# A change to a kernel

A Trainium2 kernel in raw Bass. Each change is traced through the code before it is run; then its result is given, and at the end why.

## The inputs

From the reference program:

~~~python
D_MODEL = 1024
BATCH = 1
SEQ = 2048
DEPTH = 1
N_MIXERS = 2
NORM_EPS = 1e-6
GLA_HEADS = 4
GLA_DK = D_MODEL // 2
GLA_DV = D_MODEL
GLA_DK_HEAD = GLA_DK // GLA_HEADS
GLA_DV_HEAD = GLA_DV // GLA_HEADS
GLA_RANK = 16
GLA_TAU = 16.0
GLA_CHUNK = 64
GLA_IN = 2 * GLA_DK + GLA_DV + GLA_RANK + GLA_DV
DSW_HEADS = 16
DSW_HEAD_DIM = D_MODEL // DSW_HEADS
DSW_WIDTH = DSW_HEADS * DSW_HEAD_DIM
DSW_GROUPS = ((128, 1), (512, 4), (2048, 16))
N_GROUPS = len(DSW_GROUPS)
DSW_IN = N_GROUPS * 3 * DSW_WIDTH + DSW_WIDTH
REL_BUCKETS = 32
REL_MAX_DIST = 2048
D_MIX = D_MODEL
M_HEADS = 4
M_DH = 96
M_W = M_HEADS * M_DH
M_CHUNK = 64
M_CONV = 4
A_HEADS = 6
A_KV = 2
A_DH = 64
A_W = A_HEADS * A_DH
A_KVW = A_KV * A_DH
WINDOW = 128
S_HEADS = 4
S_DH = 64
S_W = S_HEADS * S_DH
S_BLOCK = 128
EPS = 1e-6
SPLITS = (M_W, M_W, M_HEADS, M_HEADS, M_W,
          A_W, A_KVW, A_KVW, A_W,
          S_W, S_W, S_W, S_W)
N_IN = int(sum(SPLITS))
_drawn_inputs = setup_inputs
def setup_inputs(seed=0):
    out = dict(first_inputs(seed))
    for name, value in second_inputs(seed + 1).items():
        if name != "x":
            out[name + "_2"] = value
    return out
def setup_inputs(seed=0):
    import zlib
    import numpy as np
    out = dict(_drawn_inputs(seed))
    spreads = {}
    factors = {'g_post_2': 4.102,
     'm_conv_b_2': 6.072,
     'm_b_i_2': 64.0,
     'm_b_f_2': 24.224,
     'm_norm_g_2': 5.266,
     'm_skip_2': 8.0,
     'a_sinks_2': 25.303}
    for name, (base, spread) in spreads.items():
        noise = np.random.default_rng([zlib.crc32(name.encode()), seed]).standard_normal(out[name].shape)
        drawn = base * np.exp(spread * noise) if base else spread * noise
        out[name] = __import__('jax').numpy.asarray(drawn.astype(out[name].dtype))
    for name, factor in factors.items():
        out[name] = (out[name] * factor).astype(out[name].dtype)
    return out
~~~

## The kernel

This version passes the check below. Parts that the changes do not touch are left out, as marked.

~~~python
from contextlib import ExitStack
import concourse.bass as bass
from concourse import mybir
ALU = mybir.AluOpType
ACT = mybir.ActivationFunctionType
AX = mybir.AxisListType
F32 = mybir.dt.float32
BF16 = mybir.dt.bfloat16
U32 = mybir.dt.uint32
P = 128
S = 2048
D = 1024
T = 128
NT = S // T
KB = D // P
EPS = 1e-6
# ... lines 17 to 20 left out
CH = 64
# ... lines 22 to 24 left out
GA = 32
# ... lines 26 to 28 left out
    def __init__(self, eng, sem, base):
        self.eng, self.sem, self.base, self.n = eng, sem, base, 0
# ... lines 31 to 34 left out
def phase_semaphores(nc, ctx, prefix):
    held = []
    def sem(name):
        held.append(nc.alloc_semaphore(prefix + name))
        return held[-1]
# ... lines 40 to 44 left out
def gla_phase(nc, x, c, ada_w, ada_b, ada_b_cols, norm_g, w_in, w_alpha, b_alpha, norm_h, w_out, final_g, x1,
              w_all, h_hi, h_lo, mod, all_in, w_2, c_2_row, w_mod_t, b_mod_2, g_pre_2, w2_hi, w2_lo):
    with ExitStack() as ctx:
        def sb(name, shape, dt=F32):
            return ctx.enter_context(nc.sbuf_tensor("g_" + name, shape, dt))
        sem = phase_semaphores(nc, ctx, "g_")
# ... lines 51 to 54 left out
        wo_hi, wo_lo = wo_hl[:, 0], wo_hl[:, 1]
# ... lines 56 to 62 left out
        used = [0]
        def carve(n):
            at = used[0]
            used[0] += n
            assert used[0] <= NS * GIN
            return arena[:, at:at + n]
# ... lines 69 to 92 left out
        cols = sb("cols", [P, 200])
# ... lines 94 to 104 left out
        bal_col, eps_col, one_col = cols[:, 64:68], cols[:, 68:69], cols[:, 69:70]
# ... lines 106 to 112 left out
        O, KV = [O0, O1], [KV0, KV1]
# ... lines 114 to 122 left out
        q_in = [sem(f"q_in{n}") for n in range(KB)]
        ring_in = [sem(f"ring_in{n}") for n in range(8)]
        x_in = [sem(f"x_in{n}") for n in range(2)]
# ... lines 126 to 146 left out
        def slot(j):
            return piece[:, j % 2 * W2P:(j % 2 + 1) * W2P]
# ... lines 149 to 160 left out
            def wait(name, v):
                if not (isinstance(v, int) and v <= 0):
                    sp.wait_ge(s[name], v)
# ... lines 164 to 309 left out
            def wait(name, v):
                if not (isinstance(v, int) and v <= 0):
                    act.wait_ge(s[name], v)
# ... lines 313 to 469 left out
        def _(dve):
            def wait(name, v):
                if not (isinstance(v, int) and v <= 0):
                    dve.wait_ge(s[name], v)
# ... lines 474 to 653 left out
            def gate_sums(half):
                for g in range(half * KB, (half + 1) * KB):
                    kb, _, at = gate_item(g)
                    dve.wait_ge(ring_in[at], 16 * gate_turn(g))
# ... lines 658 to 706 left out
        def _(pe):
            def wait(name, v):
                if not (isinstance(v, int) and v <= 0):
                    pe.wait_ge(s[name], v)
# ... lines 711 to 724 left out
            pe.wait_ge(s["consts_ready"], 1)
# ... lines 726 to 730 left out
            def sum_modulation():
                for n in range(16):
                    pe.wait_ge(s["mod_acc"], KB * (n // 8 + 1))
                    ins = pe.matmul(KV0[:, n:n + 1], acc[:, n * P:(n + 1) * P], ones[:, 0:1], start=(n == 0), stop=(n == 15),
                                    skip_group_check=True)
# ... lines 736 to 769 left out
            def low_rank():
                cs = slice(A0, A0 + GA)
                for half in range(2):
                    for l, r in ((wi_hi, h_hi), (wi_hi, h_lo), (wi_lo, h_hi)):
                        for j in range(4):
                            kb = 4 * half + j
                            ins = pe.matmul(A[j * GA:(j + 1) * GA, 0:T], l[:, kb, cs], r[:, kb, :],
                                            start=(half == 0 and l is wi_hi and r is h_hi), stop=(half == 1 and l is wi_lo),
                                            skip_group_check=True, tile_position=(0, j * GA))
                ins.then_inc(s["glr_done"], 1)
            def tile(i, par, first=False, last=False):
# ... lines 781 to 820 left out
                for h in range(GH):
                    keys, queries = slice(h * T, h * T + CH), slice(h * T + CH, (h + 1) * T)
# ... lines 823 to 862 left out
MH, MD = 4, 96
MW = MH * MD
MB = MW // P
PIECES = [(h, b) for h in range(MH) for b in range(h * MD // P, ((h + 1) * MD - 1) // P + 1)]
TAPS = 4
AH, AKV, AD = 6, 2, 64
AG = AH // AKV
AW = AH * AD
WINDOW = 128
SH, SD = 4, 64
SW = SH * SD
FROW = 32
PARTS = [("i", MH), ("pad", FROW - MH), ("f", MH), ("u", MW), ("mz", MW), ("aq", AW), ("ak", AKV * AD), ("mv", MW),
         ("av", AKV * AD), ("az", AW), ("sq", SW), ("sk", SW), ("sz", SW), ("sv", SW)]
C0 = {n: sum(w for _, w in PARTS[:k]) for k, (n, _) in enumerate(PARTS)}
NIN = sum(w for _, w in PARTS)
W2_GROUPS = (C0["mz"], MW, AW + AKV * AD, MW + AKV * AD, AW, 2 * SW, 2 * SW)
assert sum(W2_GROUPS) == NIN
W2 = NIN + D + FROW - MH
# ... lines 882 to 885 left out
N_SIDE = N_W2 + N_MOD
assert N_SIDE == PER_TILE * (NT - 2)
# ... lines 888 to 894 stand in the diff
        w_hi, w_lo = (w_all[:, n * KB * NIN:(n + 1) * KB * NIN].rearrange("p (k n) -> p k n", k=KB) for n in range(2))
        SIZE = 23800
        arena = sb("arena", [P, SIZE])
        used = [0]
        def carve(n, dt=F32):
            at = used[0]
            used[0] += n if dt == F32 else n // 2
            assert used[0] <= SIZE, used[0]
            v = arena[:, at:used[0]]
            return v if dt == F32 else v.bitcast(dt)
# ... lines 905 to 908 left out
        u_sb = carve3(MB, T + TAPS - 1)
        cv, ec, cu, skc = (carve3(MB, T) for _ in range(4))
        ct = ec
        va, vw = carve3(MH, MD + 1), carve3(MH, MD + 1)
        qT, kT, k_tok = carve3(MH, T), carve3(MH, T), carve3(MH, MD)
        dx = carve3(MH, T)
# ... lines 915 to 921 stand in the diff
        av = carve(AKV * AD)
        av_hl = carve(2 * 3 * AKV * AD, BF16).rearrange("p (v s n) -> p v s n", v=2, s=3)
        sc = carve3(AH, 2 * T)
        ya = carve(AG * T)
        ya_hl = carve(2 * AG * T, BF16).rearrange("p (s n) -> p s n", s=2)
        sqk, sv = carve(2 * SW), carve(SW)
        sqk_hl = carve(4 * SW, BF16).rearrange("p (s n) -> p s n", s=2)
        rows = carve(10 * T)[0:MH, :].rearrange("p (n t) -> p n t", n=10)
# ... lines 930 to 943 left out
        cols = sb("cols", [P, 176])
        at = [0]
# ... lines 946 to 950 left out
        eps_col, one_col, floor_col, ssx, lnx, rsx = (col(1) for _ in range(6))
# ... lines 952 to 968 left out
        sem = phase_semaphores(nc, ctx, "m_")
        s = {n: sem(n) for n in names}
        x_in = [sem(f"x_in{n}") for n in range(2)]
# ... lines 972 to 980 left out
            def wait(name, v):
                if not (isinstance(v, int) and v <= 0):
                    eng.wait_ge(s[name], v)
# ... lines 984 to 988 left out
        def _(sp):
# ... lines 990 to 992 left out
            for n, (h, b) in enumerate(PIECES):
                at, end = max(h * MD, b * P), min((h + 1) * MD, (b + 1) * P)
                for dst, src in ((wq_sb, wq), (wk_sb, wk)):
                    small.append((dst[at - b * P:end - b * P, n, :], src[h, at - h * MD:end - h * MD, :]))
            assert len(small) == SMALL
# ... lines 998 to 1007 stand in the diff
            def tile(i, par, half, first, last):
                if not last:
                    wait("xn_done", i)
                    sp.dma_start(xs[:, 1 - par, :], x1[(i + 1) * T:(i + 2) * T, :]).then_inc(x_in[1 - par], 16)
                if first:
                    sp.dma_start(gate_d.rearrange("(b p) -> p b", p=P), mod[:, 16:24], allow_slow_non_contiguous=True)\
# ... lines 1014 to 1017 left out
                for g in range(2):
                    ps = slice(g * SD, (g + 1) * SD)
                    for v in range(2):
                        dst = sq_d[bass.ds(i * SD, SD), :].rearrange("r (v b g t) -> r v b g t", v=2, b=2, g=2)
                        sp.dma_start(dst[:, v, :, g, :], sqk_hl[ps, v, 0:SW].rearrange("p (b t) -> p b t", b=2))\
                          .then_inc(s["sq_out"], 16)
                        dst = sk_d[bass.ds(i * P + v * SD, SD), :].rearrange("r (b g t) -> r b g t", b=2, g=2)
                        sp.dma_start(dst[:, :, g, :], sqk_hl[ps, v, SW:2 * SW].rearrange("p (b t) -> p b t", b=2))\
                          .then_inc(s["sk_out"], 16)
                if not first:
# ... lines 1028 to 1039 stand in the diff
            sp.wait_ge(s["gate_out"], 16)
        @block.gpsimd
        def _(pool):
            wait = waiter(pool)
            n_pre = [0]
            def pre(ins):
                n_pre[0] += 1
                ins.then_inc(s["pool_pre"], 1)
                pool.wait_ge(s["pool_pre"], n_pre[0])
# ... lines 1049 to 1055 left out
            pre(pool.affine_select(out=ident[:], in_=ident[:], compare_op=ALU.not_equal, fill=1.0, base=0,
                                   pattern=[[-1, P]], channel_multiplier=1))
# ... lines 1058 to 1060 left out
            pre(pool.affine_select(out=sel_f[:], in_=sel_f[:], compare_op=ALU.not_equal, fill=1.0, base=0,
                                   pattern=[[-1, MH], [0, P]], channel_multiplier=1))
# ... lines 1063 to 1065 left out
            pre(pool.affine_select(out=maskneg[:], in_=maskneg[:], compare_op=ALU.is_ge, fill=MASKED, base=0,
                                   pattern=[[1, T]], channel_multiplier=-1))
            for v in (u_sb, C_st[0], m_0):
                pool.memset(v, 0.0)
            pool.memset(va[:, :, MD:MD + 1], 1.0).then_inc(s["consts_ready"], 1)
            pool.wait_ge(s["consts_ready"], 1)
# ... lines 1072 to 1075 left out
            pre(pool.affine_select(out=bias, in_=bias, compare_op=ALU.is_ge, fill=MASKED, base=WINDOW,
                                   pattern=[[0, AH], [-1, 2 * T]], channel_multiplier=1))
            pool.affine_select(out=bias, in_=bias, compare_op=ALU.is_ge, fill=MASKED, base=-1,
                               pattern=[[0, AH], [1, 2 * T]], channel_multiplier=-1).then_inc(s["bias_ready"], 1)
            pool.wait_ge(s["consts_in"], 16 * SMALL)
# ... lines 1081 to 1087 left out
            def split_ym(i):
                pool.wait_ge(s["ym_done"], i + 1)
                wait("ym_out", 16 * i)
                pool.tensor_tensor(ym_hl[:, 0], ym, wide1(T), ALU.mult).then_inc(s["ym_split"], 1)
                pool.wait_ge(s["ym_split"], 2 * i + 1)
                pool.tensor_tensor(ym_hl[:, 1], ym, ym_hl[:, 0], ALU.subtract).then_inc(s["ym_split"], 1)
            def split_ya(i):
                pool.wait_ge(s["ya_done"], i + 1)
                wait("ya_out", 16 * i)
                pool.tensor_tensor(ya_hl[:, 0], ya, ones[:].broadcast_to([P, AG * T]), ALU.mult).then_inc(s["ya_split"], 1)
                pool.wait_ge(s["ya_split"], 2 * i + 1)
                pool.tensor_tensor(ya_hl[:, 1], ya, ya_hl[:, 0], ALU.subtract).then_inc(s["ya_split"], 1)
            def tile(i, par, half, first, last):
# ... lines 1101 to 1119 left out
                slot = i % 3
# ... lines 1121 to 1123 left out
                pool.tensor_tensor(av_hl[:, 1, slot, :], av, av_hl[:, 0, slot, :], ALU.subtract).then_inc(s["av_lo"], 1)
# ... lines 1125 to 1129 left out
                pool.tensor_tensor(sqk_hl[:, 0], sqk, ones[:].broadcast_to([P, 2 * SW]), ALU.mult)\
                    .then_inc(s["sqk_split"], 1)
                pool.wait_ge(s["sqk_split"], 2 * i + 1)
# ... lines 1133 to 1138 stand in the diff
        @block.scalar
        def _(act):
            wait = waiter(act)
            act.preload_act_table_set("natural_log_exp_and_others")
            def x_stats(i, par, half, link):
                act.wait_ge(x_in[par], 16 * (half + par))
# ... lines 1145 to 1167 left out
            def weights(i, first):
                act.wait_ge(s["max_done"], i + 1)
                act.activation(es, es, ACT.Exp)
                for n in range(AH):
                    at = sc[:, n, T if first else 0:2 * T]
                    ins = act.activation(at, at, ACT.Exp, bias=ngm[:, n:n + 1], accum_out=sm[:, n:n + 1])
                ins.then_inc(s["p_done"], 1)
            def tile(i, par, half, first, last):
# ... lines 1176 to 1182 left out
                act.activation(ft, ft, ACT.Ln, bias=one_col[0:MH]).then_inc(s["gate_abs"], 1)
                wait("silu_done", i)
                wait("sz_out", 16 * (i - 1) if not first else 0)
# ... lines 1186 to 1223 left out
                act.activation(sqk[:, 0:SW], G1[:, 0:SW], ACT.Copy, scale=SD ** -0.5).then_inc(s["sqk_copied"], 1)
                act.activation(sqk[:, SW:2 * SW], G1[:, SW:2 * SW], ACT.Copy).then_inc(s["sqk_copied"], 1)
# ... lines 1226 to 1235 left out
                wait("sv_out", 16 * i)
                act.activation(sv, G1[:, 0:SW], ACT.Copy).then_inc(s["sv_copied"], 1)
# ... lines 1238 to 1245 left out
            act.wait_ge(s["consts_ready"], 1)
            all_tiles(tile)
        @block.vector
        def _(dve):
# ... lines 1250 to 1290 left out
            def p_low(i):
                for n, bank in enumerate(turned_banks(i)):
                    dve.wait_ge(s["p_hi"], 3 * i + n + 1)
                    k0 = 1 if i == 0 else 0
                    hi, lo = (pT_hl[:, v, 4 * n:4 * n + 4, :].rearrange("p (h k) t -> p h k t", k=2)[:, :, k0:2] for v in range(2))
                    dve.tensor_tensor(lo, bank[:].rearrange("p (h k t) -> p h k t", h=2, k=2)[:, :, k0:2], hi, ALU.subtract)\
                       .then_inc(s["p_lo"], 1)
            def window_out(i, par):
# ... lines 1299 to 1301 left out
                dve.tensor_tensor(ya, B6[:, 0:AG * T], z_sb[par][:, 384:768], ALU.mult).then_inc(s["ya_done"], 1)
# ... lines 1303 to 1414 left out
            dve.wait_ge(s["consts_ready"], 1)
            dve.wait_ge(s["consts_in"], 16 * SMALL)
# ... lines 1417 to 1421 left out
        def _(pe):
# ... lines 1423 to 1443 left out
            pe.wait_ge(s["consts_ready"], 1)
# ... lines 1445 to 1465 left out
            def p_times_v(i, first):
# ... lines 1467 to 1470 left out
                for n, (half, v, p) in enumerate(terms):
                    slot = (i if half else i - 1) % 3
                    for g in range(AKV):
                        gs = slice(g * AD, (g + 1) * AD)
                        ins = pe.matmul(B6[gs, 0:AG * T].rearrange("p (j t) -> p j t", j=AG), av_hl[:, v, slot, gs],
                                        pT[:, p, g, :, half, :], start=(n == 0), stop=(n == len(terms) - 1),
                                        skip_group_check=True)
# ... lines 1478 to 1484 left out
            def window_scores(i, par, first):
                for head in range(AH):
                    g, j = head // AG, head % AG
                    ps, js = slice(g * AD, (g + 1) * AD), slice(j * T, (j + 1) * T)
                    for half in range(1 if first else 0, 2):
                        slot = par if half else 1 - par
                        at = (head % 2) * 2 * T + half * T
# ... lines 1492 to 1495 left out
            def tile(i, par, half, first, last):
# ... lines 1497 to 1542 left out
                if first:
                    pe.wait_ge(s["consts_in"], 16 * SMALL)
# ... lines 1545 to 1602 left out
            turn_h(NT - 1)
NY = (MW + AW + SW) // P
# ... lines 1605 to 1618 stand in the diff
        zs = [sb(f"zs{n}", [P, 512]) for n in range(NH)]
# ... lines 1620 to 1629 stand in the diff
        y_sb = sb("y_sb", [P, UNITS, 512])
# ... lines 1631 to 1653 stand in the diff
                if v > 0:
                    eng.wait_ge(s[name], v)
            return wait
        COUNT = [UNITS * (n + 1) for n in range(NP2)]
        BASE = [sum(COUNT[:n]) for n in range(NP2 + 1)]
        NU = BASE[NP2]
# ... lines 1660 to 1673 left out
        at = 0
        for step in range(START, STEPS):
            room = (len(blocks) * (step + 1 - START)) // (STEPS - START) + 1
            n_here = 0
            while at < len(blocks) and at < room + 8 and n_here < 2:
# ... lines 1679 to 1683 left out
                y_at.setdefault(step, []).append(blocks[at])
                at += 1
                n_here += 1
        tail_blocks = blocks[at:]
        def y_end(step):
            return [(n, k) for n, k, b in y_at.get(step, []) if b == (NY if n < LAST else EARLY) - 1]
# ... lines 1690 to 1726 stand in the diff
                    if n < LAST:
                        sp.wait_ge(s["y_used"], 4 * n + 2 * (tt + 1))
# ... lines 1729 to 1757 stand in the diff
                    sp.wait_ge(s["x_out"], 32 * (n - 2))
                    load_x(n - 1)
            for n in range(NP2 - 3, NP2):
                store(n)
                if n == NP2 - 3:
                    sp.wait_ge(s["x_out"], 32 * (n + 1))
                    load_x(NP2 - 1)
            sp.wait_ge(s["x_out"], 32 * NP2)
# ... lines 1766 to 1791 stand in the diff
            for step in range(STEPS + 6):
                g, k = step - SOFT, (step - SOFT) % UNITS
                if 0 <= g < NU:
                    pool.wait_ge(s["sp_done"], g + 1)
                    wait("cs_done", g - NH + 3)
                    pool.tensor_tensor(hi[g % NH][:], sp_[k], one_col.broadcast_to([P, 512]), ALU.mult).then_inc(s["hi_done"], 1)
# ... lines 1798 to 1800 left out
                            y_add(n, k // 2, h)
        @block.scalar
# ... lines 1803 to 1809 stand in the diff
                if unit(g)[3]:
                    act.wait_ge(s["z_read"], g + 1)
                    act.activation(ab[k], zs[g % NH][:], ACT.Abs).then_inc(s["abs_done"], 1)
                else:
                    act.wait_ge(s["z_done"], g + 1)
                    act.activation(ab[k], Z[g % NZ][:], ACT.Abs).then_inc(s["abs_done"], 1)
# ... lines 1816 to 1818 left out
                act.activation(ab[k], ab[k], ACT.Ln, bias=one_col).then_inc(s["ln_done"], 1)
# ... lines 1820 to 1823 left out
            def ys_high(n):
                act.wait_ge(s["ys_done"], n + 1)
                wait("y_done", UNITS * (n - SIDES + 1))
                act.activation(ys_hi[n % SIDES][:].rearrange("p b t -> p (b t)"), ys, ACT.Copy).then_inc(s["ys_hi_done"], 1)
# ... lines 1828 to 1868 left out
            for k in range(UNITS):
                y_square(LAST, k)
# ... lines 1871 to 1877 stand in the diff
            def heads2(v):
                return v.rearrange("p (h t) -> p h t", h=2)
            def z_copy(g):
                n, u, k, diagonal, pair = unit(g)
                wait("arg_done", g - NH + 1)
                dve.wait_ge(s["z_done" if diagonal else "abs_done"], g + 1)
# ... lines 1884 to 1889 left out
            def softplus(g):
# ... lines 1891 to 1894 left out
                dve.scalar_tensor_tensor(sp_[k], zs[g % NH][:], 0.0, ab[k], ALU.max, ALU.add).then_inc(s["sp_done"], 1)
            def low(g):
                dve.wait_ge(s["hi_done"], g + 1)
                dve.tensor_tensor(lo[g % NH][:], sp_[g % UNITS], hi[g % NH][:], ALU.subtract).then_inc(s["lo_done"], 1)
            def exponent(g):
                k = g % UNITS
                dve.wait_ge(s["cs_done"], g + 1)
                wait("av_done", g - 3)
                dve.tensor_tensor(ar[k][:], zs[g % NH][:], C[k % 2][:], ALU.subtract).then_inc(s["arg_done"], 1)
# ... lines 1904 to 1912 stand in the diff
                dve.wait_ge(s["ys_hi_done"], n + 1)
                dve.tensor_tensor(ys_lo[side][:].rearrange("p b t -> p (b t)"), ys,
                                  ys_hi[side][:].rearrange("p b t -> p (b t)"), ALU.subtract).then_inc(s["ys_lo_done"], 1)
# ... lines 1916 to 1920 left out
            def y_scale(n, tt, halves=(0, 1)):
                dve.wait_ge(s["row_done"], 1)
                dve.wait_ge(s["y_stat"], 2 * n + tt + 1)
                for h in halves:
                    half = slice(h * 512, (h + 1) * 512)
                    yt = y_sb[:, 2 * tt + h, :]
# ... lines 1927 to 1933 stand in the diff
                if 0 <= step - SUMS < NU:
                    exponent(step - SUMS)
# ... lines 1936 to 1964 left out
            for tt in range(2):
                y_scale(LAST, tt)
# ... lines 1967 to 1977 stand in the diff
                wait("abs_done", g - NZ + 1)
                for j in range(2):
# ... lines 1980 to 1986 stand in the diff
                n, u, k, diagonal, pair = unit(g)
                bank = C[k % 2]
                pe.wait_ge(s["lo_done"], g + 1)
                wait("arg_done", g - 1)
# ... lines 1991 to 2000 stand in the diff
                if u == 0:
                    wait("ys_done", n)
                if u == 0 and n < 5:
                    pe.wait_ge(v_in[n], 16)
# ... lines 2005 to 2011 left out
            def y_product(n, k, b, first, last):
                side, tt, h = n % SIDES, k // 2, k % 2
                ts, cs = slice(tt * T, (tt + 1) * T), slice(h * 512, (h + 1) * 512)
# ... lines 2015 to 2021 left out
                else:
                    y_hi, y_lo = (v[side][:, b - EARLY, ts] for v in (ys_hi, ys_lo))
                pe.matmul(bank[:], y_hi, wo_hi[:, b, cs], start=first, stop=False)
                pe.matmul(bank[:], y_hi, wo_lo[:, b, cs], start=False, stop=False)
                ins = pe.matmul(bank[:], y_lo, wo_hi[:, b, cs], start=False, stop=last)
                if last:
                    ins.then_inc(s["y_done"], 1)
# ... lines 2029 to 2037 stand in the diff
                y_product(n, k, b, b == 0, b == (NY if n < LAST else EARLY) - 1)
            scores(0)
# ... lines 2040 to 2057 left out
def build(nc, a, out):
    def dram(name, shape, dt=F32):
        return nc.dram_tensor(name, shape, dt, kind="Internal").ap()
    x1 = dram("x1", [S, D])
    ym_d, ya_d = dram("ym_d", [NT * P, 2 * MB * T], BF16), dram("ya_d", [NT * P, 2 * AG * T], BF16)
    sq_d, sk_d = dram("sq_d", [NT * SD, 2 * SH * T], BF16), dram("sk_d", [NT * P, SH * T], BF16)
    sv_d, sz_d = dram("sv_d", [S, SW]), dram("sz_d", [S, SW])
    w2_hi, w2_lo, gate_d = dram("w2_hi", [D, W2], BF16), dram("w2_lo", [D, W2], BF16), dram("gate_d", [D])
    with ExitStack() as ctx:
        w_all = ctx.enter_context(nc.sbuf_tensor("w_all", [P, 2 * KB * NIN], BF16))
        h_hi = ctx.enter_context(nc.sbuf_tensor("h_hi", [P, KB, T], BF16))
        h_lo = ctx.enter_context(nc.sbuf_tensor("h_lo", [P, KB, T], BF16))
        mod = ctx.enter_context(nc.sbuf_tensor("mod", [P, 3 * KB], F32))
        sem = phase_semaphores(nc, ctx, "x_")
        all_in = [sem(f"all_in{n}") for n in range(len(W2_GROUPS))]
        gla_phase(nc, a["x"], a["c_cols"], a["ada_w"], a["ada_b"], a["ada_b_cols"], a["norm_g_cols"], a["gla_w_in"],
# ... lines 2074 to 2083 stand in the diff
         ('b_mod_2', 0, 3 * D, P), ('g_pre_2', 0, D, P), ('m_conv_w_2', 0, TAPS * MW, P),
         ('m_conv_b_2', 0, MW, P), ('m_norm_g_2', 0, MW, P), ('m_skip_2', 0, MW, P), ('m_b_i_2', 0, MH, MH),
         ('m_b_f_2', 0, MH, MH)]
_OUTS = [((1, S, D), 'float32')]
def _w_in_2_columns():
# ... lines 2089 to 2091 left out
    at, lies = 0, {}
# ... lines 2093 to 2112 left out
    for name, lo, hi, width in _COLS:
# ... lines 2114 to 2128 left out
~~~

## The check

Each version is built for the chip and then run in the instruction-level simulator with its race detector on. The run must end, and the outputs must be finite and agree with the reference within bounds. A version can fail by a data race, a semaphore race, a deadlock, NaN or inf, wrong values, a read of memory that it has not written, or a refusal by the build. The simulator fills memory that was never written with NaN and refuses most reads of bytes that still belong to an earlier tile. The race detector takes semaphore waits and drains, with what follows from them, as order. Queue order serves between TensorE's matmuls and transposes, except in the row-tile case below; on another engine it does not order a compute instruction's write after an earlier compute instruction's read, whatever the distance. It also counts as data races, when nothing orders them, two engines on one PSUM bank and 32-partition quadrant, reads included; two matmuls from different row tiles of one tiling mode into one bank and quadrant; and two Pool instructions in which different Q7 cores both read or both write the same 16 partitions, the cores being counted from each operand's start partition. A wait on an engine's compute instruction covers its earlier compute instructions. Most reads of SBUF or PSUM bytes last written under another tensor's name are refused, padding included.

## Change 1, to the kernel above

~~~diff
--- before.py
+++ after.py
@@ -888,7 +888,7 @@
 MASKED = -1e30
 SLOPES = [2.0 ** (-8.0 * (h + 1) / AH) for h in range(AH)]
 def mix_phase(nc, x1, w_all, h_hi, h_lo, mod, all_in, g_pre, conv_w, conv_b, wq, wk, b_i, b_f, norm_h, skip, sinks,
-              ym_d, ya_d, sq_d, sk_d, sv_d, sz_d, gate_d):
+              ym_d, ya_d, sq_d, sk_d, sv_d, sz_d, gate_d, stick):
     with ExitStack() as ctx:
         def sb(name, shape, dt=F32):
             return ctx.enter_context(nc.sbuf_tensor("m_" + name, shape, dt))
@@ -915,7 +915,7 @@
         C_st = [carve3(MH, MD + 1) for _ in range(NC)]
         nb, hh = carve3(MH, MD + 1), carve3(MH, MD)
         ym = carve3(MB, T)
-        ym_hl = carve(2 * MB * T, BF16).rearrange("p (s b t) -> p s b t", s=2, b=MB)
+        ym_hl = stick.ym_hl
         q_st = carve(AKV * AG * T, BF16).rearrange("p (g n) -> p g n", g=AKV)
         k_st = carve(2 * AKV * T, BF16).rearrange("p (s g t) -> p s g t", s=2, g=AKV)
         k_lo = carve(2 * AKV * T, BF16).rearrange("p (s g t) -> p s g t", s=2, g=AKV)
@@ -998,10 +998,13 @@
             sp.wait_ge(s["w_zeroed"], 2)
             for dst, src in small:
                 sp.dma_start(dst, src).then_inc(s["consts_in"], 16)
+            def load_front():
+                stick.load_k(sp, 0)
+                stick.load_q(sp, 0)
             def store_ym(i):
                 wait("ym_split", 2 * (i + 1))
                 sp.dma_start(ym_d[bass.ds(i * P, P), :], ym_hl.rearrange("p s h t -> p (s h t)"))\
-                  .then_inc(s["ym_out"], 16)
+                  .then_inc(stick.last_ym_out if i == NT - 1 else s["ym_out"], 16)
             def store_ya(i):
                 wait("ya_split", 2 * (i + 1))
                 sp.dma_start(ya_d[bass.ds(i * P, P), :], ya_hl.rearrange("p s n -> p (s n)")).then_inc(s["ya_out"], 16)
@@ -1028,12 +1031,26 @@
                     store_ya(i - 1)
                 wait("sv_copied", i + 1)
                 sp.dma_start(sv_d[bass.ds(i * P, P), :], sv).then_inc(s["sv_out"], 16)
+                if last:
+                    load_front()
                 wait("silu_done", i + 1)
                 sp.dma_start(sz_d[bass.ds(i * P, P), :], z_sb[par][:, 768:1024]).then_inc(s["sz_out"], 16)
             all_tiles(tile)
+            stick.load_k(sp, 1)
+            stick.load_q(sp, 1)
+            stick.load_v(sp, 0)
+            sp.wait_ge(s["ym_out"], 16 * 2)
+            sp.wait_ge(s["ya_out"], 16 * 2)
+            stick.load_yz(sp, 0)
             store_ya(NT - 1)
+            stick.load_wo(sp)
+            stick.load_v(sp, 1)
+            stick.load_k(sp, 2)
+            stick.load_q(sp, 2)
             store_ym(NT - 1)
-            for n in ("ym_out", "ya_out", "sv_out", "sz_out"):
+            stick.load_v(sp, 2)
+            sp.wait_ge(s["ym_out"], 16 * (NT - 1))
+            for n in ("ya_out", "sv_out", "sz_out"):
                 sp.wait_ge(s[n], 16 * NT)
             for n in ("sq_out", "sk_out"):
                 sp.wait_ge(s[n], 64 * NT)
@@ -1133,6 +1150,19 @@
                 pool.tensor_tensor(sqk_hl[:, 1], sqk, sqk_hl[:, 0], ALU.subtract).then_inc(s["sqk_split"], 1)
                 pool.wait_ge(s["silu_rec"], i + 1)
                 pool.tensor_tensor(z_sb[par], z_sb[par], e_sb, ALU.mult).then_inc(s["silu_done"], 1)
+                if i == 1:
+                    stick_consts()
+            def stick_consts():
+                pre(pool.memset(stick.eps_col, EPS))
+                pre(pool.memset(stick.one_col, 1.0))
+                for m, op, b, sign in ((stick.tri, ALU.is_ge, 0, 1), (stick.unt, ALU.is_gt, 0, -1)):
+                    pre(pool.memset(m, 1.0))
+                    pre(pool.affine_select(out=m, in_=m, compare_op=op, fill=0.0, base=b, pattern=[[-sign, P]],
+                                           channel_multiplier=sign))
+                for n in range(2):
+                    pre(pool.memset(stick.cap[:, n], -MASKED))
+                    pre(pool.affine_select(out=stick.cap[:, n], in_=stick.cap[:, n], compare_op=ALU.is_gt, fill=MASKED,
+                                           base=-T * (1 - n), pattern=[[1, 2 * T]], channel_multiplier=-1))
             all_tiles(tile)
             split_ya(NT - 1)
             split_ym(NT - 1)
@@ -1605,14 +1635,80 @@
 T2 = 2 * T
 NP2 = S // T2
 UNITS = 4
-def stick_phase(nc, x1, g_post, w2_hi, w2_lo, gate_d, ym_d, ya_d, sq_d, sk_d, sv_d, sz_d, out):
+SIDES, Q_SIDES = 4, 3
+class StickInputs:
+    def __init__(self, nc, ctx, sem, w_all, w2_hi, w2_lo, ym_d, ya_d, sq_d, sk_d, sv_d, sz_d):
+        self.w2_hi, self.w2_lo, self.ym_d, self.ya_d, self.sq_d, self.sz_d = w2_hi, w2_lo, ym_d, ya_d, sq_d, sz_d
+        self.k_blocks, self.v_blocks = (d.rearrange("(n p) f -> p n f", p=P) for d in (sk_d, sv_d))
+        used = [0]
+        def carve(n, dt=BF16):
+            at = used[0]
+            used[0] += n if dt == BF16 else 2 * n
+            assert used[0] <= 2 * KB * NIN
+            v = w_all[:, at:used[0]]
+            return v if dt == BF16 else v.bitcast(dt)
+        def slot(at):
+            return (at(2 * T2, F32).rearrange("p (b t) -> p b t", b=2),
+                    at(4 * MB * T).rearrange("p (a v b t) -> p a v b t", a=2, v=2, b=MB),
+                    at(4 * AW).rearrange("p (a v b t) -> p a v b t", a=2, v=2, b=AW // P))
+        self.k_c = carve(NT * SH * T).rearrange("p (n f) -> p n f", n=NT)
+        self.v_c = carve(NT * SW, F32).rearrange("p (n f) -> p n f", n=NT)
+        self.q = [carve(2 * SH * T2).rearrange("p (v h t) -> p v h t", v=2, h=SH) for _ in range(Q_SIDES)]
+        self.wo_hi, self.wo_lo = (carve(NY * D).rearrange("p (k d) -> p k d", k=NY) for _ in range(2))
+        self.yz = [slot(carve) for _ in range(SIDES - 1)]
+        self.new_slot = slot
+        def sb(name, shape, dt=F32):
+            return ctx.enter_context(nc.sbuf_tensor("b_" + name, shape, dt))[:]
+        self.tri, self.unt = sb("tri", [P, P], BF16), sb("unt", [P, P], BF16)
+        self.cap = sb("cap", [P, 2, T2])
+        cols = sb("cols", [P, 2])
+        self.eps_col, self.one_col = cols[:, 0:1], cols[:, 1:2]
+        self.last_ym_out, self.wo_in = sem("last_ym_out"), sem("wo_in")
+        self.ym_hl = sb("ym_hl", [P, 2, MB, T], BF16)
+        self.k_in = [sem(f"k_in{n}") for n in range(5)]
+        self.v_in = [sem(f"v_in{n}") for n in range(5)]
+        self.q_in = [sem(f"q_in{side}") for side in range(Q_SIDES)]
+        self.yz_in = [sem(f"yz_in{side}") for side in range(SIDES)]
+    def load_k(self, sp, n):
+        a, b = 2 * n, 2 * n + 2 if n < 4 else NT
+        sp.dma_start(self.k_c[:, a:b], self.k_blocks[:, a:b]).then_inc(self.k_in[n], 16)
+    def load_v(self, sp, n):
+        a, b = 2 * n, 2 * n + 2 if n < 4 else NT
+        sp.dma_start(self.v_c[:, a:b], self.v_blocks[:, a:b]).then_inc(self.v_in[n], 16)
+    def load_q(self, sp, n):
+        side = n % Q_SIDES
+        src = self.sq_d[2 * n * SD:(2 * n + 2) * SD, :].rearrange("(a r) (c t) -> r c a t", a=2, t=T)
+        for half in range(2):
+            dst = self.q[side][half * SD:(half + 1) * SD].rearrange("p v h (a t) -> p (v h) a t", a=2)
+            for a in range(2):
+                sp.dma_start(dst[:, :, a], src[:, :, a]).then_inc(self.q_in[side], 16)
+    def load_yz(self, sp, n):
+        side = n % SIDES
+        rows = slice(2 * n * P, (2 * n + 2) * P)
+        sz, ym, ya = self.yz[side]
+        for tt in range(2):
+            sp.dma_start(sz[:, :, tt * T:(tt + 1) * T], self.sz_d[(2 * n + tt) * P:(2 * n + tt + 1) * P, :].rearrange("p (b t) -> p b t", b=2))\
+              .then_inc(self.yz_in[side], 16)
+        for dst, src in ((ym, self.ym_d), (ya, self.ya_d)):
+            sp.dma_start(dst.rearrange("p a v b t -> p a (v b t)"), src[rows, :].rearrange("(a p) f -> p a f", a=2))\
+              .then_inc(self.yz_in[side], 16)
+    def load_wo(self, sp):
+        for dst, src in ((self.wo_hi, self.w2_hi), (self.wo_lo, self.w2_lo)):
+            sp.dma_start(dst, src[:, NIN:NIN + D].rearrange("(k p) n -> p k n", p=P)).then_inc(self.wo_in, 16)
+def stick_phase(nc, x1, g_post, gate_d, stick, out):
     with ExitStack() as ctx:
         def sb(name, shape, dt=F32):
             return ctx.enter_context(nc.sbuf_tensor("s_" + name, shape, dt))
-        SIDES = 4
-        wo_hi, wo_lo = sb("wo_hi", [P, NY, D], BF16), sb("wo_lo", [P, NY, D], BF16)
-        k_c = sb("k_c", [P, NT, SH * T], BF16)
-        v_c = sb("v_c", [P, NT, SW])
+        wo_hi, wo_lo, k_c, v_c, q_sb = stick.wo_hi, stick.wo_lo, stick.k_c, stick.v_c, stick.q
+        yz_4 = sb("yz_4", [P, 4 * T2 + 4 * MB * T + 4 * AW], BF16)[:]
+        yz_used = [0]
+        def carve_4(n, dt=BF16):
+            at = yz_used[0]
+            yz_used[0] += n if dt == BF16 else 2 * n
+            v = yz_4[:, at:yz_used[0]]
+            return v if dt == BF16 else v.bitcast(dt)
+        stick.yz.append(stick.new_slot(carve_4))
+        sz_sb, ym_sb, ya_sb = ([slot[n] for slot in stick.yz] for n in range(3))
         ab = [sb(f"ab{n}", [P, 512])[:] for n in range(UNITS)]
         sp_ = [sb(f"sp{n}", [P, 512])[:] for n in range(UNITS)]
         NH = 6
@@ -1620,10 +1716,6 @@
         ar = [sb(f"ar{n}", [P, 512]) for n in range(UNITS)]
         hi = [sb(f"hi{n}", [P, 512], BF16) for n in range(NH)]
         lo = [sb(f"lo{n}", [P, 512], BF16) for n in range(NH)]
-        q_sb = [sb(f"q{n}", [P, 2, SH, T2], BF16) for n in range(2)]
-        sz_sb = [sb(f"sz{n}", [P, 2, T2]) for n in range(SIDES)]
-        ym_sb = [sb(f"ym{n}", [P, 2, 2, MB, T], BF16) for n in range(SIDES)]
-        ya_sb = [sb(f"ya{n}", [P, 2, 2, AW // P, T], BF16) for n in range(SIDES)]
         ys = sb("ys", [P, 512])[:]
         ys_hi, ys_lo = ([sb(f"ys_{v}{n}", [P, 2, T2], BF16) for n in range(SIDES)] for v in ("hi", "lo"))
         xr = [sb(f"xr{n}", [P, 2, D]) for n in range(2)]
@@ -1631,23 +1723,19 @@
         y_part = sb("y_part", [P, UNITS, 512])
         junk = sb("junk", [P, 512], BF16)
         gp_row, g_row = sb("gp_row", [P, D]), sb("g_row", [P, D])
-        tri, unt = sb("tri", [P, P], BF16), sb("unt", [P, P], BF16)
-        cap = sb("cap", [P, 2, T2])
+        tri, unt, cap, eps_col, one_col = stick.tri, stick.unt, stick.cap, stick.eps_col, stick.one_col
         cols = sb("cols", [P, 64])
-        eps_col, one_col = cols[:, 24:25], cols[:, 25:26]
         ssy, sst, lny, rsy = cols[:, 26:30], cols[:, 30:32], cols[:, 32:34], cols[:, 34:36]
         banks = [ctx.enter_context(nc.psum_tensor(f"s_bank{b}", [P, 512], F32)) for b in range(8)]
         NZ = 3
         Z, C, O, M = banks[0:3], banks[3:5], banks[5], banks[6:8]
-        names = ("consts_in pool_pre consts_ready wo_in row_done x_in x_out "
+        names = ("consts_in row_done x_out "
                  "z_done z_read abs_done abs_exp ln_done sp_done hi_done lo_done cs_done arg_done a_done av_done "
                  "ys_done ys_hi_done ys_lo_done y_done y_read part_read y_sq y_stat_mid y_stat y_scaled y_used y_last").split()
         sem = phase_semaphores(nc, ctx, "s_")
         s = {n: sem(n) for n in names}
-        k_in = [sem(f"k_in{n}") for n in range(5)]
-        v_in = [sem(f"v_in{n}") for n in range(5)]
-        q_in = [sem(f"q_in{side}") for side in range(2)]
-        yz_in = [sem(f"yz_in{side}") for side in range(SIDES)]
+        x_in = [sem(f"x_in{n}") for n in range(2)]
+        k_in, v_in, q_in, yz_in, wo_in = stick.k_in, stick.v_in, stick.q_in, stick.yz_in, stick.wo_in
         block = ctx.enter_context(nc.Block())
         def waiter(eng):
             def wait(name, v):
@@ -1690,37 +1778,16 @@
         @block.sync
         def _(sp):
             wait = waiter(sp)
-            k_blocks, v_blocks = (d.rearrange("(n p) f -> p n f", p=P) for d in (sk_d, sv_d))
-            def load_k(n):
-                a, b = 2 * n, 2 * n + 2 if n < 4 else NT
-                sp.dma_start(k_c[:, a:b], k_blocks[:, a:b]).then_inc(k_in[n], 16)
-            def load_v(n):
-                a, b = 2 * n, 2 * n + 2 if n < 4 else NT
-                sp.dma_start(v_c[:, a:b], v_blocks[:, a:b]).then_inc(v_in[n], 16)
             def load_q(n):
-                side = n % 2
-                wait("z_done", BASE[n - 1] if n >= 2 else 0)
-                for tt in range(2):
-                    ts = slice(tt * T, (tt + 1) * T)
-                    for half in range(2):
-                        sp.dma_start(q_sb[side][half * SD:(half + 1) * SD, :, :, ts].rearrange("p v h t -> p (v h) t"),
-                                     sq_d[(2 * n + tt) * SD:(2 * n + tt + 1) * SD, :].rearrange("r (n t) -> r n t", t=T))\
-                          .then_inc(q_in[side], 16)
+                wait("z_done", BASE[n - Q_SIDES + 1] if n >= Q_SIDES else 0)
+                stick.load_q(sp, n)
             def load_yz(n):
-                side = n % SIDES
                 wait("y_done", UNITS * (n - SIDES + 1))
-                for tt in range(2):
-                    ts = slice(tt * T, (tt + 1) * T)
-                    rows = slice((2 * n + tt) * P, (2 * n + tt + 1) * P)
-                    sp.dma_start(sz_sb[side][:, :, ts], sz_d[rows, :].rearrange("p (b t) -> p b t", b=2))\
-                      .then_inc(yz_in[side], 16)
-                    sp.dma_start(ym_sb[side][:, tt].rearrange("p s b t -> p (s b t)"), ym_d[rows, :]).then_inc(yz_in[side], 16)
-                    sp.dma_start(ya_sb[side][:, tt].rearrange("p s h t -> p (s h t)"), ya_d[rows, :])\
-                      .then_inc(yz_in[side], 16)
+                stick.load_yz(sp, n)
             def load_x(n):
                 for tt in range(2):
                     rows = slice((2 * n + tt) * T, (2 * n + tt + 1) * T)
-                    sp.dma_start(xr[n % 2][:, tt, :], x1[rows, :]).then_inc(s["x_in"], 16)
+                    sp.dma_start(xr[n % 2][:, tt, :], x1[rows, :]).then_inc(x_in[n % 2], 16)
             def store(n):
                 for tt in range(2):
                     rows = slice((2 * n + tt) * T, (2 * n + tt + 1) * T)
@@ -1729,29 +1796,20 @@
                     else:
                         sp.wait_ge(s["y_last"], 2 * (tt + 1))
                     sp.dma_start(out[rows, :], xr[n % 2][:, tt, :]).then_inc(s["x_out"], 16)
-            load_k(0)
-            load_q(0)
-            load_k(1)
-            load_q(1)
-            for n in range(2):
-                load_v(n)
-            load_k(2)
-            load_v(2)
-            load_yz(0)
-            load_k(3)
-            for dst, src in ((wo_hi, w2_hi), (wo_lo, w2_lo)):
-                sp.dma_start(dst[:], src[:, NIN:NIN + D].rearrange("(k p) n -> p k n", p=P)).then_inc(s["wo_in"], 16)
-            load_v(3)
             load_yz(1)
-            load_k(4)
-            load_v(4)
+            stick.load_k(sp, 3)
+            stick.load_v(sp, 3)
+            sp.wait_ge(stick.last_ym_out, 16)
+            stick.load_k(sp, 4)
+            stick.load_v(sp, 4)
             for dst, src in ((g_row[:], gate_d), (gp_row[:], g_post[0])):
                 sp.dma_start(dst, src.partition_broadcast(P)).then_inc(s["consts_in"], 16)
             load_x(0)
             load_x(1)
             for n in range(1, NP2):
+                if n + 2 < NP2:
+                    load_q(n + 2)
                 if n + 1 < NP2:
-                    load_q(n + 1)
                     load_yz(n + 1)
                 if n >= 3:
                     store(n - 3)
@@ -1766,26 +1824,9 @@
         @block.gpsimd
         def _(pool):
             wait = waiter(pool)
-            n_pre = [0]
-            def pre(ins):
-                n_pre[0] += 1
-                ins.then_inc(s["pool_pre"], 1)
-                pool.wait_ge(s["pool_pre"], n_pre[0])
-            pre(pool.memset(eps_col, EPS))
-            pre(pool.memset(one_col, 1.0))
-            for m, op, b in ((tri, ALU.is_ge, 0), (unt, ALU.is_gt, 0)):
-                pre(pool.memset(m[:], 1.0))
-                sign = 1 if m is tri else -1
-                pre(pool.affine_select(out=m[:], in_=m[:], compare_op=op, fill=0.0, base=b, pattern=[[-sign, P]],
-                                       channel_multiplier=sign))
-            for n in range(2):
-                pre(pool.memset(cap[:, n], -MASKED))
-                pre(pool.affine_select(out=cap[:, n], in_=cap[:, n], compare_op=ALU.is_gt, fill=MASKED,
-                                       base=-T * (1 - n), pattern=[[1, T2]], channel_multiplier=-1))
-            pool.memset(cols[:, 42:43], 0.0).then_inc(s["consts_ready"], 1)
             def y_add(n, tt, h):
                 half = slice(h * 512, (h + 1) * 512)
-                pool.wait_ge(s["x_in"], 32 * (n + 1))
+                pool.wait_ge(x_in[n % 2], 32 * (n // 2 + 1))
                 pool.wait_ge(s["y_scaled"], 4 * n + 2 * tt + h + 1)
                 pool.tensor_tensor(xr[n % 2][:, tt, half], xr[n % 2][:, tt, half], y_sb[:, 2 * tt + h, :], ALU.add)\
                     .then_inc(s["y_used"], 1)
@@ -1803,7 +1844,6 @@
         def _(act):
             wait = waiter(act)
             act.preload_act_table_set("natural_log_exp_and_others")
-            act.wait_ge(s["consts_ready"], 1)
             def z_abs_exp_ln(g):
                 k = g % UNITS
                 wait("sp_done", g - 3)
@@ -1871,7 +1911,6 @@
         @block.vector
         def _(dve):
             wait = waiter(dve)
-            dve.wait_ge(s["consts_ready"], 1)
             def rows():
                 dve.wait_ge(s["consts_in"], 32)
                 dve.tensor_tensor(gp_row[:], gp_row[:], g_row[:], ALU.mult).then_inc(s["row_done"], 1)
@@ -1904,9 +1943,9 @@
             def gate(n):
                 side = n % SIDES
                 dve.wait_ge(s["av_done"], BASE[n + 1])
-                dve.wait_ge(yz_in[side], 96 * (n // SIDES + 1))
+                dve.wait_ge(yz_in[side], 64 * (n // SIDES + 1))
                 wait("ys_lo_done", n)
-                dve.tensor_tensor(ys, O[:], sz_sb[side][:].rearrange("p b t -> p (b t)"), ALU.mult)\
+                dve.tensor_tensor(ys, O[:], sz_sb[side].rearrange("p b t -> p (b t)"), ALU.mult)\
                    .then_inc(s["ys_done"], 1)
             def ys_low(n):
                 side = n % SIDES
@@ -1927,7 +1966,7 @@
                     dve.scalar_tensor_tensor(yt, yt, rsy[:, tt:tt + 1], gp_row[:, half], ALU.mult, ALU.mult)\
                        .then_inc(s["y_scaled"], 1)
                     if n == LAST:
-                        dve.wait_ge(s["x_in"], 32 * (n + 1))
+                        dve.wait_ge(x_in[n % 2], 32 * (n // 2 + 1))
                         dve.wait_ge(s["y_scaled"], 4 * n + 2 * tt + h + 1)
                         dve.tensor_tensor(xr[n % 2][:, tt, half], xr[n % 2][:, tt, half], yt, ALU.add).then_inc(s["y_last"], 1)
             for step in range(STEPS):
@@ -1967,11 +2006,10 @@
         @block.tensor
         def _(pe):
             wait = waiter(pe)
-            pe.wait_ge(s["consts_ready"], 1)
             def scores(g):
                 n, u, k, diagonal, pair = unit(g)
                 if u == 0:
-                    pe.wait_ge(q_in[n % 2], 64 * (n // 2 + 1))
+                    pe.wait_ge(q_in[n % Q_SIDES], 64 * (n // Q_SIDES + 1))
                     if n < 5:
                         pe.wait_ge(k_in[n], 16)
                 wait("z_read", g - NZ + 1)
@@ -1980,7 +2018,7 @@
                     h = 2 * (k % 2) + j
                     keys = k_c[:, 2 * pair + (1 - k // 2), h * T:(h + 1) * T]
                     for v in range(2):
-                        ins = pe.matmul(Z[g % NZ][:, j * T2:(j + 1) * T2], keys, q_sb[n % 2][:, v, h, :],
+                        ins = pe.matmul(Z[g % NZ][:, j * T2:(j + 1) * T2], keys, q_sb[n % Q_SIDES][:, v, h, :],
                                         start=(v == 0), stop=(v == 1))
                 ins.then_inc(s["z_done"], 1)
             def sums(g):
@@ -1991,10 +2029,10 @@
                 start = diagonal and k < 2
                 if not start:
                     pk = (g - 2) % NH
-                    pe.matmul(bank[:], unt[:], hi[pk][:], start=False, stop=False, skip_group_check=True)
-                    pe.matmul(bank[:], unt[:], lo[pk][:], start=False, stop=False, skip_group_check=True)
-                pe.matmul(bank[:], tri[:], hi[g % NH][:], start=start, stop=False, skip_group_check=True)
-                pe.matmul(bank[:], tri[:], lo[g % NH][:], start=False, stop=True, skip_group_check=True)\
+                    pe.matmul(bank[:], unt, hi[pk][:], start=False, stop=False, skip_group_check=True)
+                    pe.matmul(bank[:], unt, lo[pk][:], start=False, stop=False, skip_group_check=True)
+                pe.matmul(bank[:], tri, hi[g % NH][:], start=start, stop=False, skip_group_check=True)
+                pe.matmul(bank[:], tri, lo[g % NH][:], start=False, stop=True, skip_group_check=True)\
                   .then_inc(s["cs_done"], 1)
             def values(g):
                 n, u, k, diagonal, pair = unit(g)
@@ -2029,9 +2067,9 @@
             def y_early(n, k, b):
                 if b == 0:
                     if n == 0 and k == 0:
-                        pe.wait_ge(s["wo_in"], 32)
+                        pe.wait_ge(wo_in, 32)
                     if k == 0:
-                        pe.wait_ge(yz_in[n % SIDES], 96 * (n // SIDES + 1))
+                        pe.wait_ge(yz_in[n % SIDES], 64 * (n // SIDES + 1))
                     done = UNITS * n + k - 1
                     wait("y_read", min(done, UNITS * LAST))
                     wait("part_read", done - UNITS * LAST)
@@ -2074,10 +2112,11 @@
                   a["gla_w_alpha"], a["gla_b_alpha_cols"], a["gla_norm_g"], a["gla_w_out"], a["final_g"], x1,
                   w_all, h_hi, h_lo, mod, all_in, a["w_2"], a["c_2"][0], a["w_mod_2_t"], a["b_mod_2_cols"], a["g_pre_2_cols"],
                   w2_hi, w2_lo)
+        stick = StickInputs(nc, ctx, sem, w_all, w2_hi, w2_lo, ym_d, ya_d, sq_d, sk_d, sv_d, sz_d)
         mix_phase(nc, x1, w_all, h_hi, h_lo, mod, all_in, a["g_pre_2_cols"], a["m_conv_w_2_cols"],
                   a["m_conv_b_2_cols"], a["m_wq_2"][0], a["m_wk_2"][0], a["m_b_i_2_cols"], a["m_b_f_2_cols"],
-                  a["m_norm_g_2_cols"], a["m_skip_2_cols"], a["a_sinks_2"][0], ym_d, ya_d, sq_d, sk_d, sv_d, sz_d, gate_d)
-    stick_phase(nc, x1, a["g_post_2"], w2_hi, w2_lo, gate_d, ym_d, ya_d, sq_d, sk_d, sv_d, sz_d, out[0])
+                  a["m_norm_g_2_cols"], a["m_skip_2_cols"], a["a_sinks_2"][0], ym_d, ya_d, sq_d, sk_d, sv_d, sz_d, gate_d, stick)
+        stick_phase(nc, x1, a["g_post_2"], gate_d, stick, out[0])
 _INS = ['x', 'ada_w', 'ada_b', 'gla_norm_g', 'gla_w_out', 'final_g',
         'c_2', 'g_post_2', 'm_wq_2', 'm_wk_2', 'a_sinks_2']
 _COLS = [('c', 0, D, P), ('ada_b', 0, 2 * D, P), ('norm_g', 0, D, P), ('gla_b_alpha', 0, GH * GDK, P),
~~~

### Trace

1. Diff in order.
 - `mix_phase` gains `stick`. `ym_hl` leaves the arena for `stick.ym_hl`.
 - The mix SP queue gains `load_front` in the last tile, then loads of k, q, v, yz and wo after the loop. The last ym store increments `last_ym_out`.
 - Pool gains `stick_consts` at `i == 1`.
 - `StickInputs` carves k_c, v_c, three q, wo and three yz slots out of `w_all`, and allocates `b_` tensors and 19 semaphores.
 - `stick_phase` drops its own copies, adds `yz_4`, splits `x_in` in two, drops `consts_ready`, and changes the yz counts from 96 to 64 and the q sides from 2 to 3.
 - `build` moves the `stick_phase` call inside the `with` that holds `w_all`, `h_hi`, `h_lo` and `mod`.

2. Does the carve fit `w_all`? NIN = 4+28+4+384+384+384+128+384+128+384+4·256 = 3236, so `w_all` has 2·8·3236 = 51776 bf16 columns. k_c takes 16·512 = 8192, v_c 16·256·2 = 8192, q 3·2048 = 6144, and wo 2·8·1024 = 16384, which makes 38912. A yz slot is 1024+1536+1536 = 4096, and three make 51200. The assert holds, and the fp32 views start at even columns, so they are aligned.

3. Does `load_front` overwrite weights that TensorE still reads? It stands after `wait("sv_copied", i + 1)`. ScalarE's `act.activation(sv, G1[:, 0:SW], ...)` follows the sv matmuls, and the Trainium skill's TensorE page states that matmuls start and complete in program order. `sv` is the last column group in `PARTS`. The order of groups inside the PE tile is left out, so that sv is read last is not shown. No printed line contradicts it.

4. Are the DRAM sources landed? `load_k(0)` and `load_q(0)` read blocks 0 and 1 in tile 15. The waits before the sqk split (1125-1129) are left out; the stores of those blocks lie some fourteen tiles back, which by itself does not show them landed. For v, ScalarE's `wait("sv_out", 16 * i)` at i = 15 covers tiles 0 to 14, and SP then waits for `sv_copied`. For ym, `split_ym(i)` waits for `16 * i` before overwriting `ym_hl`, so the stores go one at a time and `ym_out` at 32 means tiles 0 and 1. The `ya_out` wait is likewise exact. Loads k 0-2 and v 0-2 need no block above 5.

5. Can the last ym store lose its source or its order? Its source is now the persistent `b_ym_hl`, so the end of the mix phase does not reuse those bytes. `sp.wait_ge(stick.last_ym_out, 16)` precedes every later yz load that needs tile 15, namely `load_yz(7)`. The mix end waits for `16 * (NT - 1)` on `ym_out`, which matches 15 stores. `i == NT - 1` and `i == 1` need a plain integer `i`; `all_tiles` is left out, while `p_low` already branches on `i == 0`.

6. Semaphore counts. One `load_q` makes 2 halves × 2 tiles = 4 DMAs, 64. One `load_yz` makes 2 sz + ym + ya = 4 DMAs, 64, and both 64-waits match. `x_in[n % 2]` at `32 * (n // 2 + 1)` gives 32 for n = 0, 1 and 128 for n = 6, 7. `load_q(3)` waits for `BASE[1]`, the end of n = 0, the earlier user of side 0. The middle `load_q(5)` waits for `BASE[3]`, which frees side 2, and the last `load_q(7)` waits for `BASE[5]`, which frees side 1. No cycle appears.

7. Constants. `stick_consts` wraps every memset and affine_select in `pre`, so each Pool instruction is waited for before the next. The removed `consts_ready` waits in stick had guarded `tri`, `unt`, `cap` and the two columns. These are now written in the mix block, before the stick block starts. `stick_consts` is defined after `tile` but before `all_tiles(tile)` calls it.

8. Does SBUF hold what is live in stick? All allocations of this phase are printed. In bytes per partition:
 - ab 8192, sp_ 8192, zs 6·2048 = 12288, ar 8192, hi and lo 12·1024 = 12288, giving 49152.
 - ys 2048, ys_hi and ys_lo 8·1024 = 8192, xr 16384, y_sb 8192, y_part 8192, junk 1024, giving 93184.
 - gp_row and g_row 8192, cols 256, yz_4 4096·2 = 8192, giving 109824.

9. The outer tensors are now live as well, because `stick_phase(nc, x1, a["g_post_2"], gate_d, stick, out[0])` is indented under the `with`. `w_all` is 103552, `h_hi` and `h_lo` 4096, `mod` 96. The `b_` tensors are tri and unt 512, cap 2048, cols 8 and ym_hl 1536, together 4104. The sum is 111848, and with stick's own 109824 it is 221672 bytes.

10. Which limit applies? The Trainium skill's SBUF page gives 224 KiB active on trn2 and about 208 KiB usable after the 16 KiB DMA-descriptor scratch, which is 212992 bytes. The total is 8680 above that, before any padding.

11. Check against the old version. Without the outer tensors it had 109824 − 8192 = 101632, plus wo 32768, k_c 16384, v_c 16384, q 8192, sz 8192, ym and ya 24576, and tri, unt and cap 2560. That makes 210688, which is 2304 below the limit, so the sizing here agrees with a passing build. The growth of 10984 comes from `w_all` plus `yz_4` exceeding what they replace by 5248, from h and mod by 4192, and from ym_hl and the small columns by 1544. No printed line frees `h_hi`, `h_lo` or a stick buffer in return, and no printed line shows the scratch being given up.

12. Mix total: 107744 + arena 95200 + cols 704 + 4104 = 207752 plus tensors left out. It cannot be completed and adds no verdict.

13. Weighing. The ordering and counts close as far as they are printed; the riskiest new access is `load_front` over `w_all`, held by the `sv_copied` wait. The space fault would be met first, while the kernel is built, and holds on every schedule if the scratch is reserved as stated. The forecast is a refusal for lack of SBUF in the stick phase; the remaining doubt is whether this build keeps the 16 KiB reserve.

Verdict before the run: the build refuses it (chance of passing: 40 in 100).

### Result

The version passed the check.

## Why change 1 passed

A near version failed with a semaphore race:

~~~text
SemaphoreRace: Pool (I-26509) waits for semaphore $128 s_x_in >= 32, which can be met by SP (I-26339) (incremented it to 16), SP (I-26340) (incremented it to 32) and also by SP (I-26341) (incremented it to 48), SP (I-26342) (incremented it to 64): on hardware the wait may pass after either.
~~~

From that version to this one:

~~~diff
--- before.py
+++ after.py
@@ -1730,9 +1730,10 @@
         NZ = 3
         Z, C, O, M = banks[0:3], banks[3:5], banks[5], banks[6:8]
-        names = ("consts_in row_done x_in x_out "
+        names = ("consts_in row_done x_out "
                  "z_done z_read abs_done abs_exp ln_done sp_done hi_done lo_done cs_done arg_done a_done av_done "
                  "ys_done ys_hi_done ys_lo_done y_done y_read part_read y_sq y_stat_mid y_stat y_scaled y_used y_last").split()
         sem = phase_semaphores(nc, ctx, "s_")
         s = {n: sem(n) for n in names}
+        x_in = [sem(f"x_in{n}") for n in range(2)]
         k_in, v_in, q_in, yz_in, wo_in = stick.k_in, stick.v_in, stick.q_in, stick.yz_in, stick.wo_in
         block = ctx.enter_context(nc.Block())
@@ -1787,5 +1788,5 @@
                 for tt in range(2):
                     rows = slice((2 * n + tt) * T, (2 * n + tt + 1) * T)
-                    sp.dma_start(xr[n % 2][:, tt, :], x1[rows, :]).then_inc(s["x_in"], 16)
+                    sp.dma_start(xr[n % 2][:, tt, :], x1[rows, :]).then_inc(x_in[n % 2], 16)
             def store(n):
                 for tt in range(2):
@@ -1826,5 +1827,5 @@
             def y_add(n, tt, h):
                 half = slice(h * 512, (h + 1) * 512)
-                pool.wait_ge(s["x_in"], 32 * (n + 1))
+                pool.wait_ge(x_in[n % 2], 32 * (n // 2 + 1))
                 pool.wait_ge(s["y_scaled"], 4 * n + 2 * tt + h + 1)
                 pool.tensor_tensor(xr[n % 2][:, tt, half], xr[n % 2][:, tt, half], y_sb[:, 2 * tt + h, :], ALU.add)\
@@ -1966,5 +1967,5 @@
                        .then_inc(s["y_scaled"], 1)
                     if n == LAST:
-                        dve.wait_ge(s["x_in"], 32 * (n + 1))
+                        dve.wait_ge(x_in[n % 2], 32 * (n // 2 + 1))
                         dve.wait_ge(s["y_scaled"], 4 * n + 2 * tt + h + 1)
                         dve.tensor_tensor(xr[n % 2][:, tt, half], xr[n % 2][:, tt, half], yt, ALU.add).then_inc(s["y_last"], 1)
~~~

The place most likely to break is the x prefetch. SP issues `load_x(0)` and `load_x(1)` with no wait between them, so four DMAs are in flight. `.then_inc(x_in[n % 2], 16)` gives each `xr` side its own semaphore, and `x_in[n % 2]` at `32 * (n // 2 + 1)` can be met only when both of that side's loads have ended. `load_x(2)` follows `store(0)`, whose `y_used` wait lies behind Pool's wait on side 0.

The near version put all four on `s["x_in"]`. Its message shows 16, 32, 48 and 64 from four SP increments against a Pool wait for 32: `load_x(0)`, `load_x(1)` and `y_add(0, ...)`. The deciding rule is in the message. The DMA page gives the chip's reason: two DMAs in flight on one semaphore can fill each other's count.

The original kernel passed with the shared semaphore. There `load_q(2)` was issued after `load_x(1)` on the same queue and over the same SDMA engines, and a DMA's increment lands only after every earlier write from its SDMA engine, so TensorE's wait on `load_q(2)` also covered the x loads and their increments. Here `load_q(2)` is issued in the mix phase, before them.

Space holds too: the build accepted the 221672 bytes, though lying under the active 229376 does not by itself show that they fit.

The trace in hindsight. Step 10 failed: "The total is 8680 above that". It took the SBUF page's roughly 208 KiB usable as this build's limit, without support in the code. The sums recount correctly, but 221672 is 7704 below the 224 KiB active size, and the build accepted it; the result and the 208 KiB figure disagree for this build. Step 11 offered 210688 for the old version as agreement, yet that total fits under both limits and could not tell them apart. The printed code could show the total; it could not show that the reserve applied. Step 13 named that doubt and still forecast a refusal; it also called `load_front` the riskiest access, while the near version failed at the x loads.

Step 6 checked the `x_in` totals, 32 and 128, but never asked which increments could meet them. `load_x(0)` directly followed by `load_x(1)`, with `load_q(2)` no longer issued behind them, shows why the split was needed. Steps 3 to 5 and 7 support a pass.

To carry over. When a prefetch is moved across phases, check for each wait on a shared DMA semaphore which in-flight increments can meet it. A space total between a page's usable and active figures does not by itself establish a refusal.
